# State-space scan: state tile stored position-major with an extra shifted row, and the matmuls, scan steps, half swap and readout that use it

A Trainium2 kernel in Tile, reviewed for correctness before it was run.

## The reference

~~~python
import math
import jax, jax.numpy as jnp
from jax import lax
import numpy as np
D_MODEL = 1024
BATCH = 1
SEQ = 2048
DEPTH = 1
GRID_W = 64
CTX_LEN = 256
SSM_WIDTH = D_MODEL // 2
SSM_GROUP = 16
SSM_GROUPS = SSM_WIDTH // SSM_GROUP
SSM_STATE = 64
CONV_WIDTH = D_MODEL
CONV_K = 31
FFN_HIDDEN = ((8 * D_MODEL // 3 + 255) // 256) * 256
N_MOD = 6
W_IN_COLS = SSM_WIDTH + 2 * CONV_WIDTH + 2 * D_MODEL
EPS = 1e-6
STEP_MIN = 1e-3
STEP_MAX = 1e-1
POS_BASE = 10000.0
kernel_name = 'hybrid_s5_conformer_dit_block'
def _rmsnorm(x, g):
    x32 = x.astype(jnp.float32)
    y = x32 * lax.rsqrt(jnp.mean(x32 * x32, axis=-1, keepdims=True) + EPS)
    return (y * g.astype(jnp.float32)).astype(x.dtype)
def _layernorm(x, g, b):
    x32 = x.astype(jnp.float32)
    mu = jnp.mean(x32, axis=-1, keepdims=True)
    xc = x32 - mu
    var = jnp.mean(xc * xc, axis=-1, keepdims=True)
    y = xc * lax.rsqrt(var + EPS) * g.astype(jnp.float32) + b.astype(jnp.float32)
    return y.astype(x.dtype)
def _modulate(x, g, shift, scale):
    return _rmsnorm(x, g) * (1 + scale) + shift
def _pos2d(rows, cols, dim, dtype):
    q = dim // 4
    omega = 1.0 / (POS_BASE ** (jnp.arange(q, dtype=jnp.float32) / q))
    r = jnp.repeat(jnp.arange(rows, dtype=jnp.float32), cols)[:, None] * omega
    cl = jnp.tile(jnp.arange(cols, dtype=jnp.float32), rows)[:, None] * omega
    return jnp.concatenate([jnp.sin(r), jnp.cos(r), jnp.sin(cl), jnp.cos(cl)], axis=-1).astype(dtype)
def _s5_discretize(lam_re, lam_im, log_step, b_re, b_im):
    lam_re = lam_re.astype(jnp.float32)
    lam_im = lam_im.astype(jnp.float32)
    b_re = b_re.astype(jnp.float32)
    b_im = b_im.astype(jnp.float32)
    dt = jnp.exp(log_step.astype(jnp.float32))[:, None]
    mag = jnp.exp(lam_re * dt)
    ang = lam_im * dt
    lb_re = mag * jnp.cos(ang)
    lb_im = mag * jnp.sin(ang)
    num_re = lb_re - 1.0
    num_im = lb_im
    den = lam_re * lam_re + lam_im * lam_im
    f_re = (num_re * lam_re + num_im * lam_im) / den
    f_im = (num_im * lam_re - num_re * lam_im) / den
    bt_re = f_re[..., None] * b_re - f_im[..., None] * b_im
    bt_im = f_re[..., None] * b_im + f_im[..., None] * b_re
    return lb_re, lb_im, bt_re, bt_im
def _scan_combine(e1, e2):
    a1r, a1i, b1r, b1i = e1
    a2r, a2i, b2r, b2i = e2
    return (a2r * a1r - a2i * a1i,
            a2r * a1i + a2i * a1r,
            a2r * b1r - a2i * b1i + b2r,
            a2r * b1i + a2i * b1r + b2i)
def _s5_states(u, lb_re, lb_im, bt_re, bt_im, h0, reverse):
    b, n, _ = u.shape
    ug = u.astype(jnp.float32).reshape(b, n, SSM_GROUPS, SSM_GROUP)
    bu_re = jnp.einsum('bngc,gpc->bngp', ug, bt_re)
    bu_im = jnp.einsum('bngc,gpc->bngp', ug, bt_im)
    if h0 is not None:
        h0_re, h0_im = h0
        edge = n - 1 if reverse else 0
        bu_re = bu_re.at[:, edge].add(lb_re * h0_re - lb_im * h0_im)
        bu_im = bu_im.at[:, edge].add(lb_re * h0_im + lb_im * h0_re)
    a_re = jnp.broadcast_to(lb_re, bu_re.shape)
    a_im = jnp.broadcast_to(lb_im, bu_im.shape)
    _, _, h_re, h_im = lax.associative_scan(_scan_combine, (a_re, a_im, bu_re, bu_im), reverse=reverse, axis=1)
    return h_re, h_im
def _s5_readout(h_re, h_im, c_re, c_im):
    b, n = h_re.shape[:2]
    y = jnp.einsum('bngp,gcp->bngc', h_re, c_re) - jnp.einsum('bngp,gcp->bngc', h_im, c_im)
    return y.reshape(b, n, SSM_WIDTH)
def _s5_bidirectional(u_lat, u_ctx, lam_re, lam_im, log_step, b_re, b_im, c_re, c_im, ctx_out):
    y_lat = []
    y_ctx = []
    for direction, reverse in ((0, False), (1, True)):
        lb_re, lb_im, bt_re, bt_im = _s5_discretize(lam_re[direction], lam_im[direction], log_step[direction], b_re[direction], b_im[direction])
        cr = c_re[direction].astype(jnp.float32)
        ci = c_im[direction].astype(jnp.float32)
        hc_re, hc_im = _s5_states(u_ctx, lb_re, lb_im, bt_re, bt_im, None, reverse)
        edge = 0 if reverse else -1
        h0 = (hc_re[:, edge], hc_im[:, edge])
        hl_re, hl_im = _s5_states(u_lat, lb_re, lb_im, bt_re, bt_im, h0, reverse)
        y_lat.append(_s5_readout(hl_re, hl_im, cr, ci))
        if ctx_out:
            y_ctx.append(_s5_readout(hc_re, hc_im, cr, ci))
    y_lat_sum = y_lat[0] + y_lat[1]
    y_ctx_sum = (y_ctx[0] + y_ctx[1]) if ctx_out else None
    return y_lat_sum, y_ctx_sum
def _mixer(p, y_ssm, ssm_d, w_glu, w_proj_a, dw_kernel, dw_bias, cn_g, cn_b, w_proj_b, w_out):
    o1 = SSM_WIDTH
    o2 = o1 + 2 * CONV_WIDTH
    o3 = o2 + D_MODEL
    u_a = p[..., :o1]
    v = p[..., o1:o2]
    g_a = p[..., o2:o3]
    g_b = p[..., o3:]
    ya = y_ssm.astype(u_a.dtype) + ssm_d * u_a
    ya = jax.nn.gelu(ya)
    ya = ya * jax.nn.sigmoid(ya @ w_glu)
    vb = v[..., :CONV_WIDTH] * jax.nn.sigmoid(v[..., CONV_WIDTH:])
    vb = lax.conv_general_dilated(vb, dw_kernel[:, None, :], window_strides=(1,),
                                  padding=((CONV_K // 2, CONV_K // 2),),
                                  dimension_numbers=('NWC', 'WIO', 'NWC'),
                                  feature_group_count=CONV_WIDTH) + dw_bias
    vb = jax.nn.silu(_layernorm(vb, cn_g, cn_b))
    merged = jax.nn.sigmoid(g_a) * (ya @ w_proj_a) + jax.nn.sigmoid(g_b) * (vb @ w_proj_b)
    return merged @ w_out
def _swiglu(h, wg, wu, wd):
    return (jax.nn.silu(h @ wg) * (h @ wu)) @ wd
def setup_inputs(seed: int = 0) -> dict:
    key = jax.random.key(seed)
    ks = jax.random.split(key, 32)
    f32 = jnp.float32
    def nrm(k, shape, scale):
        return jax.random.normal(k, shape, f32) * scale
    G, P, CH = SSM_GROUPS, SSM_STATE, SSM_GROUP
    lam_im_base = (jnp.pi * jnp.arange(P, dtype=f32))
    return {
        'x': nrm(ks[0], (BATCH, SEQ, D_MODEL), 1.0),
        'c': nrm(ks[1], (BATCH, D_MODEL), 1.0),
        'ctx': nrm(ks[2], (BATCH, CTX_LEN, D_MODEL), 1.0),
        'c_ctx': nrm(ks[3], (D_MODEL,), 1.0),
        'w_mod': nrm(ks[4], (DEPTH, D_MODEL, N_MOD * D_MODEL), 0.5 * D_MODEL ** -0.5),
        'b_mod': nrm(ks[5], (DEPTH, N_MOD * D_MODEL), 0.02),
        'norm1_g': 1.0 + nrm(ks[6], (DEPTH, D_MODEL), 0.05),
        'norm2_g': 1.0 + nrm(ks[7], (DEPTH, D_MODEL), 0.05),
        'w_in': nrm(ks[8], (DEPTH, D_MODEL, W_IN_COLS), D_MODEL ** -0.5),
        'ssm_lam_re': -0.5 + nrm(ks[9], (DEPTH, 2, G, P), 0.01),
        'ssm_lam_im': lam_im_base + nrm(ks[10], (DEPTH, 2, G, P), 0.01),
        'ssm_log_step': jax.random.uniform(ks[11], (DEPTH, 2, G), f32, math.log(STEP_MIN), math.log(STEP_MAX)),
        'ssm_b_re': nrm(ks[12], (DEPTH, 2, G, P, CH), (2 * CH) ** -0.5),
        'ssm_b_im': nrm(ks[13], (DEPTH, 2, G, P, CH), (2 * CH) ** -0.5),
        'ssm_c_re': nrm(ks[14], (DEPTH, 2, G, CH, P), (2 * P) ** -0.5),
        'ssm_c_im': nrm(ks[15], (DEPTH, 2, G, CH, P), (2 * P) ** -0.5),
        'ssm_d': nrm(ks[16], (DEPTH, SSM_WIDTH), 1.0),
        'w_glu': nrm(ks[17], (DEPTH, SSM_WIDTH, SSM_WIDTH), SSM_WIDTH ** -0.5),
        'w_proj_a': nrm(ks[18], (DEPTH, SSM_WIDTH, D_MODEL), SSM_WIDTH ** -0.5),
        'dw_kernel': nrm(ks[19], (DEPTH, CONV_K, CONV_WIDTH), CONV_K ** -0.5),
        'dw_bias': nrm(ks[20], (DEPTH, CONV_WIDTH), 0.02),
        'conv_norm_g': 1.0 + nrm(ks[21], (DEPTH, CONV_WIDTH), 0.05),
        'conv_norm_b': nrm(ks[22], (DEPTH, CONV_WIDTH), 0.02),
        'w_proj_b': nrm(ks[23], (DEPTH, CONV_WIDTH, D_MODEL), CONV_WIDTH ** -0.5),
        'w_out': nrm(ks[24], (DEPTH, D_MODEL, D_MODEL), D_MODEL ** -0.5),
        'w_ffn_gate': nrm(ks[25], (DEPTH, D_MODEL, FFN_HIDDEN), D_MODEL ** -0.5),
        'w_ffn_up': nrm(ks[26], (DEPTH, D_MODEL, FFN_HIDDEN), D_MODEL ** -0.5),
        'w_ffn_down': nrm(ks[27], (DEPTH, FFN_HIDDEN, D_MODEL), FFN_HIDDEN ** -0.5),
        'norm_f_g': 1.0 + nrm(ks[28], (D_MODEL,), 0.05),
    }
def reference(x, c, ctx, c_ctx, w_mod, b_mod, norm1_g, norm2_g, w_in,
              ssm_lam_re, ssm_lam_im, ssm_log_step, ssm_b_re, ssm_b_im, ssm_c_re, ssm_c_im, ssm_d,
              w_glu, w_proj_a, dw_kernel, dw_bias, conv_norm_g, conv_norm_b, w_proj_b, w_out,
              w_ffn_gate, w_ffn_up, w_ffn_down, norm_f_g):
    n_lat = x.shape[1]
    rows = n_lat // GRID_W
    x = x + _pos2d(rows, GRID_W, D_MODEL, x.dtype)[None]
    for l in range(DEPTH):
        last = l == DEPTH - 1
        mod = jax.nn.silu(c) @ w_mod[l] + b_mod[l]
        sh1, sc1, g1, sh2, sc2, g2 = jnp.split(mod[:, None, :], N_MOD, axis=-1)
        mod_c = jax.nn.silu(c_ctx) @ w_mod[l] + b_mod[l]
        csh1, csc1, cg1, csh2, csc2, cg2 = jnp.split(mod_c, N_MOD, axis=-1)
        h = _modulate(x, norm1_g[l], sh1, sc1)
        hc = _modulate(ctx, norm1_g[l], csh1, csc1)
        p = h @ w_in[l]
        pc = hc @ (w_in[l][:, :SSM_WIDTH] if last else w_in[l])
        y_lat, y_ctx = _s5_bidirectional(p[..., :SSM_WIDTH], pc[..., :SSM_WIDTH],
                                         ssm_lam_re[l], ssm_lam_im[l], ssm_log_step[l],
                                         ssm_b_re[l], ssm_b_im[l], ssm_c_re[l], ssm_c_im[l],
                                         not last)
        mix_params = (ssm_d[l], w_glu[l], w_proj_a[l], dw_kernel[l], dw_bias[l],
                      conv_norm_g[l], conv_norm_b[l], w_proj_b[l], w_out[l])
        x = x + g1 * _mixer(p, y_lat, *mix_params)
        x = x + g2 * _swiglu(_modulate(x, norm2_g[l], sh2, sc2), w_ffn_gate[l], w_ffn_up[l], w_ffn_down[l])
        if not last:
            ctx = ctx + cg1 * _mixer(pc, y_ctx, *mix_params)
            ctx = ctx + cg2 * _swiglu(_modulate(ctx, norm2_g[l], csh2, csc2), w_ffn_gate[l], w_ffn_up[l], w_ffn_down[l])
    return _rmsnorm(x, norm_f_g)
_drawn_inputs = setup_inputs
def setup_inputs(seed=0):
    import zlib
    import numpy as np
    out = dict(_drawn_inputs(seed))
    spreads = {}
    factors = {'ctx': 64.0,
     'c_ctx': 64.0,
     'b_mod': 3.768,
     'norm1_g': 8.0,
     'norm2_g': 4.405,
     'ssm_lam_re': 64.0,
     'ssm_lam_im': 64.0,
     'ssm_log_step': 64.0,
     'ssm_b_re': 64.0,
     'ssm_b_im': 64.0,
     'ssm_c_re': 64.0,
     'ssm_c_im': 64.0,
     'w_glu': 3.436,
     'dw_bias': 8.0,
     'conv_norm_g': 8.0,
     'conv_norm_b': 26.541}
    for name, (base, spread) in spreads.items():
        noise = np.random.default_rng([zlib.crc32(name.encode()), seed]).standard_normal(out[name].shape)
        drawn = base * np.exp(spread * noise) if base else spread * noise
        out[name] = __import__('jax').numpy.asarray(drawn.astype(out[name].dtype))
    for name, factor in factors.items():
        out[name] = (out[name] * factor).astype(out[name].dtype)
    return out
~~~

## The kernel before

This version passed the check below.

Parts that the change does not touch are left out, as marked.

~~~python
import math
from contextlib import ExitStack
import numpy as np
import concourse.bass as bass
import concourse.tile as tile
from concourse import mybir
F32 = mybir.dt.float32
F32R = mybir.dt.float32r
BF16 = mybir.dt.bfloat16
I32 = mybir.dt.int32
AF = mybir.ActivationFunctionType
OP = mybir.AluOpType
PSUM = bass.MemoryType.PSUM
DRAM = bass.MemoryType.DRAM
D = 1024
N = 2048
GRID_W = 64
EPS = 1e-6
HALF = 1024
NCH = 32 + 256
NU = 8
MAGIC = 12582912.0
RATE = (0.75, 0.65, 0.61, 0.53, 0.56)
CREDIT = 3.0
W_BUILD, W_NORM, W_MOD = 4, 4, 20
W_IN, W_SWAP, W_OUT = 2, 6, 2
LAG = 4
G_EARLY = 14
DESCRIPTORS = 8192
GAP_L, GAP_V, GAP_R = 1440, 1792, 2016
class Kernel:
    def __init__(self, tc, A, out, ctx):
        self.tc = tc
        self.nc = tc.nc
        self.A = A
        self.out = out
        self.ctx = ctx
        self.uid = 0
        self.bgq = []
# ... lines 40 to 42 left out
    def nm(self, s):
        self.uid += 1
        return f"{s}_{self.uid}"
    def bg(self, gen, first=False, wait=0):
        e = [gen, self.sub + wait]
        self.bgq.insert(0 if first else len(self.bgq), e)
        return e
    def step(self, e):
        tok = next(e[0], None)
        if tok is None:
            self.bgq.remove(e)
            return False
        if isinstance(tok, tuple):
            e[1] = self.sub + tok[0]
        else:
            self.credit -= tok
        return True
    def tick(self):
        self.sub += 1
# ... lines 62 to 66 left out
    def behind(self, ins, lag=1):
        cur = self.nc.cur_bb.bb.instructions
        n = 0
        for i in reversed(cur):
            if i is not ins.ins and i.engine == ins.ins.engine:
                n += 1
                if n == lag:
                    self.tc.add_manual_dep(
# ... lines 75 to 80 left out
    def order(self, ins, prev):
        self.tc.add_manual_dep(
            ins.ins,
            prev.ins.name,
            mybir.DependencyInfo(mybir.DependencyClass.NoSync, mybir.DependencyReason.DATA),
            reason="order",
# ... lines 87 to 93 left out
    def t4(self, dt=F32, shape=(128, 1024), name="t"):
        return self.tp.tile(list(shape), dt, tag="t", name=self.nm(name))
    def slot(self, which, dt=F32R, shape=(128, 1024), name="s"):
        pool = self.pp if which == "P" else self.qp
        return pool.tile(list(shape), dt, tag="s" + which, name=self.nm(name))
    def mm(self, shape=(128, 1024)):
        return self.psm.tile(list(shape), F32, tag="mm", name=self.nm("mm"))
    def ms(self, shape=(128, 512)):
        return self.pss.tile(list(shape), F32, tag="ms", name=self.nm("ms"))
    def newton(self, pool, ms_ap, n):
        nc = self.nc
        v = pool.tile([128, 8], F32, tag="nv", name=self.nm("nv"))[:, 0:n]
        t = pool.tile([128, 8], F32, tag="nt", name=self.nm("nt"))[:, 0:n]
        y = pool.tile([128, 8], F32, tag="ny", name=self.nm("ny"))[:, 0:n]
# ... lines 108 to 115 left out
    def wload(self, src, ahead=True, raw=None):
        nc = self.nc
        K, C = src.shape
        kt = K // 128
        with self.tc.high_priority() if ahead else ExitStack():
            if raw is None:
                raw = self.wraw(src)
            hi = self.wp.tile([128, kt, C], F32R, tag="hi", name=self.nm("hi"))
            nc.scalar.activation(hi, raw, AF.Copy)
            lo = self.wp.tile([128, kt, C], F32R, tag="lo", name=self.nm("lo"))
            nc.vector.tensor_tensor(lo, raw, hi.bitcast(F32), op=OP.subtract)
        self.dve()
        return hi, lo
    def wraw(self, src):
        K, C = src.shape
        raw = self.wp.tile([128, K // 128, C], F32, tag="raw", name=self.nm("raw"))
        self.nc.sync.dma_start(raw, src.rearrange("(k p) c -> p k c", p=128))
        return raw
    def gemm(self, ps, w, c0, mhi, mlo, width=1024, blocks=None):
# ... lines 135 to 139 left out
        for b in blocks or range(nb):
            for k in range(kt):
                for j, (wt, mv) in enumerate(((whi, mhi), (whi, mlo), (wlo, mhi))):
                    nc.tensor.matmul(
                        ps[:, b * bw : (b + 1) * bw],
                        wt[:, k, c0 : c0 + 128],
# ... lines 146 to 150 left out
    def split(self, full, hi, lo):
        nc = self.nc
        nc.scalar.activation(hi, full, AF.Copy)
        nc.vector.tensor_tensor(lo, full, hi.bitcast(F32), op=OP.subtract)
    def gap(self, name, size, side=None):
        pool = self.ctx.enter_context(self.tc.tile_pool(name=name, bufs=1, side=side))
        self.nc.gpsimd.memset(pool.tile([128, size // 4], F32, name=name), 0.0)
    def setup(self):
        tc, nc, A, ctx = self.tc, self.nc, self.A, self.ctx
        self.cp = ctx.enter_context(tc.tile_pool(name="const", bufs=1))
        self.small = ctx.enter_context(tc.tile_pool(name="small", bufs=2))
        self.gap("gapl", GAP_L)
        self.gap("gapr", GAP_R, side="right")
        self.wp = ctx.enter_context(tc.tile_pool(name="wp", bufs=2))
        self.tp = ctx.enter_context(tc.tile_pool(name="tp", bufs=4))
        self.psm = ctx.enter_context(tc.tile_pool(name="psm", bufs=3, space=PSUM))
        self.pss = ctx.enter_context(tc.tile_pool(name="pss", bufs=2, space=PSUM))
        self.dp = ctx.enter_context(tc.tile_pool(name="dram", bufs=1, space=DRAM))
        cp, dp = self.cp, self.dp
        dt = lambda shape, name: dp.tile(shape, F32, name=name, tag=name)
# ... lines 171 to 182 left out
        self.ident = cp.tile([128, 128], F32, name="ident")
        nc.sync.dma_start(self.ident, A["ident"])
        crow = cp.tile([16, 128], F32, name="crow")
        nc.scalar.dma_start(crow[0:8, :], A["c"].rearrange("o (r p) -> (o r) p", p=128))
        nc.scalar.dma_start(crow[8:16, :], A["c_ctx"].rearrange("(r p) -> r p", p=128))
        self.onesm = cp.tile([128, 128], F32, name="onesm")
        nc.vector.memset(self.onesm, 1.0 / D)
        ps = self.ms([128, 2, 8])
        nc.tensor.transpose(ps.rearrange("p w k -> p (w k)"), crow, self.ident[0:16, 0:16])
        self.sc = cp.tile([128, 8, 2], F32, name="sc")
        nc.scalar.activation(self.sc.rearrange("p k w -> p w k"), ps, AF.Silu)
    def vectors(self):
# ... lines 195 to 204 left out
        ps = self.ms([128, 88])
        nc.tensor.transpose(ps, rows, self.ident[0:88, 0:88])
        self.vec = cp.tile([128, 88], F32, name="vec")
        nc.vector.tensor_copy(self.vec, ps)
        self.dwk = cp.tile([128, 8, 31], F32, name="dwk")
# ... lines 210 to 212 left out
        for k in range(8):
            nc.tensor.transpose(ps[:, k, :], dwr[:, k * 128 : (k + 1) * 128], self.ident[0:31, 0:31])
        nc.vector.tensor_copy(self.dwk, ps)
        self.sh1 = cp.tile([128, 8, 2], F32, name="sh1")
        self.s1 = cp.tile([128, 8, 2], F32, name="s1")
        self.mod2 = cp.tile([128, 32], F32, name="mod2")
        self.s2 = cp.tile([128, 8], F32, name="s2")
# ... lines 220 to 232 left out
    def mod_first(self, bp, mid):
        nc = self.nc
        cs = bp.tile([128, 8, 2, 2], F32R, tag="cs", name="cs")
        with self.tc.high_priority():
            nc.scalar.activation(cs[:, :, 0, :], self.sc, AF.Copy)
            nc.vector.tensor_tensor(cs[:, :, 1, :], self.sc, cs[:, :, 0, :].bitcast(F32), op=OP.subtract)
        acc = [self.mm([2, 1024]), self.mm([4, 1024])]
        for k in range(8):
# ... lines 241 to 243 left out
            for hh in (1, 0):
                w = self.wm[k, hh]
                if hh:
                    hi = self.wp.tile([128, 1024], F32R, tag="hi", name=self.nm("mhi"))
                    lo = self.wp.tile([128, 1024], F32R, tag="lo", name=self.nm("mlo"))
# ... lines 249 to 253 left out
                for b in range(2):
                    bs = slice(b * 512, (b + 1) * 512)
                    for x in parts:
                        with self.tc.high_priority():
                            nc.tensor.matmul(acc[hh][:, bs], c, x[:, bs], start=(k == 0 and x is parts[0]), stop=(k == 7 and x is parts[-1]))
        with self.tc.high_priority():
            ps = self.ms([128, 48])
            rows = [self.t4(shape=(4, 1024), name="mrow") for _ in range(2)]
            nc.vector.tensor_copy(rows[0][0:2, :], acc[0])
            nc.scalar.activation(rows[1], acc[1], AF.Copy)
            for m in range(8):
                nc.tensor.transpose(ps[:, 16 + 4 * m : 20 + 4 * m], rows[1][:, m * 128 : (m + 1) * 128], self.ident[0:4, 0:4])
            for m in range(8):
                nc.tensor.transpose(ps[:, 2 * m : 2 * m + 2], rows[0][0:2, m * 128 : (m + 1) * 128], self.ident[0:2, 0:2])
            shift = ps[:, 0:16].rearrange("p (k a) -> p k a", a=2)
            scale = ps[:, 16:48].rearrange("p (k a b) -> p k a b", a=2, b=2)
            b = self.vcol["b_mod"]
            bias = self.vec[:, b : b + 16].unsqueeze(2).to_broadcast([128, 16, 2])
            nc.vector.tensor_tensor(self.s1, scale[:, :, 1, :], bias[:, 8:16, :], op=OP.add)
            nc.vector.tensor_tensor(self.s1, self.s1, scale[:, :, 0, :], op=OP.add)
            g = self.vcol["norm1_g"]
            gb = self.vec[:, g : g + 8].unsqueeze(2).to_broadcast([128, 8, 2])
            nc.vector.scalar_tensor_tensor(self.s1, self.s1, 1.0, gb, op0=OP.add, op1=OP.mult)
            last = nc.vector.tensor_tensor(self.sh1, shift, bias[:, 0:8, :], op=OP.add)
        return last
    def mod_rest(self, vp):
        nc, A = self.nc, self.A
        for g in range(4):
            acc = vp.tile([128, HALF], F32, tag="csum", name=self.nm("mr"))
            for k in range(8):
# ... lines 284 to 286 left out
                if k == 0:
                    nc.scalar.activation(acc, w, AF.Copy, scale=self.sc[:, k, 0:1])
                else:
                    nc.vector.scalar_tensor_tensor(acc, w, self.sc[:, k, 0:1], acc, op0=OP.mult, op1=OP.add)
# ... lines 291 to 293 left out
            for m in range(8):
                nc.tensor.matmul(ps[:, m : m + 1], acc[:, m * 128 : (m + 1) * 128], self.onesm[:, 0:1], start=True, stop=True)
            b = self.vcol["b_mod"] + 16 + 8 * g
            nc.vector.scalar_tensor_tensor(self.mod2[:, g * 8 : g * 8 + 8], ps, float(D), self.vec[:, b : b + 8], op0=OP.mult, op1=OP.add)
# ... lines 298 to 302 left out
    def norm_stat(self, sp, tiles, pos, res, posr=None):
        nc, A = self.nc, self.A
        nt = len(tiles)
        ss = self.small.tile([128, nt], F32, tag="ss", name=self.nm("ss"))
        for i, (xt, t) in enumerate(tiles):
            if pos:
                if posr is not None:
                    sel = sp.tile([32, 128], F32R, tag="nf", name=self.nm("sel"), bufs=2)
                    nc.vector.tensor_copy(sel.rearrange("r (h j) -> r h j", h=2), self.ident[0:32, 2 * t : 2 * t + 2].unsqueeze(2).to_broadcast([32, 2, 64]))
                    pr = self.ms()
                    for p, q in enumerate(posr):
                        nc.tensor.matmul(pr, sel, q, start=(p == 0), stop=(p == 1))
                else:
                    pr = sp.tile([128, 512], F32, tag="nf", name=self.nm("pr"), bufs=2)
# ... lines 317 to 320 left out
            junk = sp.tile([128, 1024], BF16, tag="xts", name=self.nm("junk"), bufs=2)
# ... lines 322 to 331 left out
        row = sp.tile([128, 256], F32, tag="row", name=self.nm("row"))
        nc.scalar.activation(row, ps[:, 0 : nt * 128], AF.Copy)
        res.append(row)
    def norm_turn(self, sp, tiles, row, pos, k, dst):
        nc = self.nc
        W = len(tiles) * 128
# ... lines 338 to 343 left out
    def norm_spill(self, sp, tiles, k, ps=None):
        nc = self.nc
        W = len(tiles) * 128
        if ps is None:
            ps = self.ms()
            for i, (xt, t) in enumerate(tiles):
                nc.tensor.transpose(ps[:, i * 128 : (i + 1) * 128], xt[:, k * 128 : (k + 1) * 128], self.ident)
        tok = tiles[0][1] * 128
        st = sp.tile([128, 512], F32, tag="xts", name=self.nm("xts"), bufs=2)[:, 0:W]
        nc.scalar.activation(st, ps[:, 0:W], AF.Copy)
        nc.gpsimd.dma_start(self.d_xt[k, :, tok : tok + W], st)
    def norm_go(self, sp, tiles, row, which, hi, lo, col0, pos):
        nc = self.nc
        W = len(tiles) * 128
        for k in range(8):
            f = sp.tile([128, 512], F32, tag="nf", name=self.nm("nf"), bufs=2)[:, 0:W]
# ... lines 360 to 363 left out
            nc.scalar.activation(f, f, AF.Identity, bias=b, scale=s)
            nc.scalar.activation(h, f, AF.Copy)
            nc.vector.tensor_tensor(l, f, h.bitcast(F32), op=OP.subtract)
            yield 0.4
            yield (2,)
    def norm_first(self, sp, xn, hi, lo, col0):
        nc = self.nc
        late = None
        for k in range(9):
            if k < 8:
                ps = self.mm([128, 512]) if k % 2 else self.ms()
                for i in range(4):
                    nc.tensor.transpose(ps[:, i * 128 : (i + 1) * 128], xn[i][:, k * 128 : (k + 1) * 128], self.ident)
                f = sp.tile([128, 512], F32, tag="nf" if k % 2 else "xts", name=self.nm("nf"), bufs=2)
                s, b = self.s1[:, k, 0:1], self.sh1[:, k, 0:1]
# ... lines 379 to 396 left out
    def build_prep(self, bp, xq):
        nc, A = self.nc, self.A
        v = nc.vector
        TT, TS, STT = v.tensor_tensor, v.tensor_scalar, v.scalar_tensor_tensor
        sm = lambda n: bp.tile([128, 32], F32, name=n, tag=n)
        ld = bp.tile([32, 3, 128], F32, name="ld", tag="Zs")
        nc.scalar.dma_start(ld[:, 0, :], A["ssm_lam_re"][0].rearrange("d (r g) p -> (d r) (g p)", g=2))
        nc.scalar.dma_start(ld[:, 1, :], A["ssm_lam_im"][0].rearrange("d (r g) p -> (d r) (g p)", g=2))
        ls = bp.tile([32, 2], F32, name="ls")
        nc.scalar.dma_start(ls, A["ssm_log_step"][0].rearrange("d (r g) -> (d r) g", g=2))
        v.tensor_copy(ld[:, 2, :].rearrange("q (g p) -> q g p", g=2), ls.unsqueeze(2).to_broadcast([32, 2, 64]))
        ps = self.ms([128, 96])
        for i in range(3):
            nc.tensor.transpose(ps[:, i * 32 : (i + 1) * 32], ld[:, i, :], self.ident[0:32, 0:32])
        prm = bp.tile([128, 96], F32, name="prm")
        v.tensor_copy(prm, ps)
        lr, li, lst = prm[:, 0:32], prm[:, 32:64], prm[:, 64:96]
        Ct = bp.tile([128, 2, 32, 16], F32, name="Ct")
        for r, nme in enumerate(("ssm_c_re", "ssm_c_im")):
# ... lines 416 to 423 left out
            for q in range(4):
                nc.tensor.transpose(ps[:, q * 128 : (q + 1) * 128], Cr[:, q].rearrange("k g p -> k (g p)"), self.ident)
            v.tensor_copy(Ct[:, r].rearrange("p a c -> p (a c)"), ps)
            yield (0,)
        dsk = bp.tile([32, 16], F32, name="dsk")
        dsr = bp.tile([16, 32], F32, name="dsr")
        nc.scalar.dma_start(dsr, A["ssm_d"][0].rearrange("(r q) -> r q", q=32))
        ps = self.ms([32, 16])
        nc.tensor.transpose(ps, dsr, self.ident[0:16, 0:16])
        v.tensor_copy(dsk, ps)
        eye = bp.tile([32, 16], F32, name="eye")
# ... lines 435 to 479 left out
        L = bp.tile([128, 2, 9, 32], F32, name="L")
# ... lines 481 to 484 left out
        tw = bp.tile([128, 8, 32], F32, name="tw")
        def cmul(T, base, lo_, n, dst):
            br = T[:, 0, base : base + 1, :].to_broadcast([128, n, 32])
            bi = T[:, 1, base : base + 1, :].to_broadcast([128, n, 32])
            xr, xi = T[:, 0, lo_ : lo_ + n, :], T[:, 1, lo_ : lo_ + n, :]
            yr, yi = T[:, 0, dst : dst + n, :], T[:, 1, dst : dst + n, :]
            w = tw[:, 0:n, :]
            TT(yr, xr, br, op=OP.mult)
# ... lines 493 to 507 left out
        Ax = bp.tile([128, 2, 6, 32], F32, name="Ax")
# ... lines 509 to 512 left out
        for pl, (ri, sg) in enumerate(((0, 1.0), (1, -1.0), (1, 1.0))):
            AT = xq("AT", F32, (128, NU, 13, 2, n))
            for d in range(2):
                for T, c0, c1 in ((At, 0, 8), (Ax, 8, 13)):
                    src = T[:, ri, c0 - c1 :, d * 16 : d * 16 + 16]
                    TS(AT[:, :, c0:c1, d, :], src.rearrange("p i (u n) -> p u i n", n=n), sg, None, op0=OP.mult)
            nc.gpsimd.dma_start(self.d_a[:, :, pl * 13 * 2 * n : (pl + 1) * 13 * 2 * n].rearrange("u p x -> p u x"), AT.rearrange("p u b c d -> p u (b c d)"))
        fr, fi = sm("fr"), sm("fi")
        TT(ea, lr, lr, op=OP.mult)
# ... lines 522 to 535 left out
        Bt = bp.tile([128, 2, 32, 16], F32, name="Bt")
        for r, nme in enumerate(("ssm_b_re", "ssm_b_im")):
            nc.scalar.dma_start(Br[:, r], A[nme][0].rearrange("d (r g) p c -> (g p) (d r) c", g=2))
        frb, fib = (x.unsqueeze(2).to_broadcast([128, 32, 16]) for x in (fr, fi))
        tb = bp.tile([128, 32, 16], F32, name="tb", tag="Zs")
        TT(Bt[:, 0], Br[:, 0], frb, op=OP.mult)
# ... lines 542 to 546 left out
        BD = bp.tile([128, 2, 2, 2, 32], F32, name="BD")
# ... lines 548 to 550 left out
    def build(self, bp, p0):
        nc = self.nc
        v = nc.vector
        TT, STT = v.tensor_tensor, v.scalar_tensor_tensor
        L, Bt, Ct, dsk, eye, BD = self.bs
        n = 2
        Zs = bp.tile([32, n, 240], F32, name=self.nm("Zs"), tag="Zs")
        CR = []
        for d in range(2):
            pd = d * 16 + p0
            lv = lambda r, e, w: L[:, r, e, pd : pd + n].rearrange("p j n -> p n j").unsqueeze(3).to_broadcast([128, n, w, 16])
            bc = lambda T, r, w: T[:, r, pd : pd + n, :].unsqueeze(2).to_broadcast([128, n, w, 16])
            wk = lambda t, w: bp.tile([128, n, 9, 16], F32, tag=t, name=self.nm(t))[:, :, 0:w, :]
            e = slice(7, None, -1) if d == 0 else slice(0, 8)
            Lr, Li, Bbr, Bbi = lv(0, e, 8), lv(1, e, 8), bc(Bt, 0, 8), bc(Bt, 1, 8)
            a, b, t, t2 = wk("wr", 8), wk("wi", 8), wk("wt", 8), wk("wu", 8)
            TT(a, Lr, Bbr, op=OP.mult)
            TT(t, Li, Bbi, op=OP.mult)
            TT(b, Lr, Bbi, op=OP.mult)
            TT(a, a, t, op=OP.subtract)
            TT(t2, Li, Bbr, op=OP.mult)
            TT(b, b, t2, op=OP.add)
            yield 2.4
            yield (W_BUILD,)
            for i in range(n):
                pr = p0 + i
                ps = self.ms([128, 2, 2, 64])
                for r, x in enumerate((a, b)):
                    nc.tensor.transpose(ps[:, r].rearrange("k g p -> k (g p)"), x[:, i].rearrange("p j c -> p (j c)"), self.ident)
                st = bp.tile([128, 2, 2, 64], F32, tag="st", name=self.nm("st"))
                nc.scalar.activation(st, ps.rearrange("k r g p -> k g r p"), AF.Copy)
                nc.sync.dma_start(self.d_in[d, 2 * pr : 2 * pr + 2].rearrange("g k m -> k g m"), st.rearrange("k g r p -> k g (r p)"))
                yield (1,)
            e = slice(0, 9) if d == 0 else slice(8, None, -1)
            Lr, Li, Cbr, Cbi = lv(0, e, 9), lv(1, e, 9), bc(Ct, 0, 9), bc(Ct, 1, 9)
            t, t2 = wk("wt", 9), wk("wu", 9)
            cr, ci = wk(f"cr{d}", 9), wk(f"ci{d}", 9)
            TT(cr, Lr, Cbr, op=OP.mult)
            TT(t, Li, Cbi, op=OP.mult)
            TT(ci, Lr, Cbi, op=OP.mult)
            TT(cr, cr, t, op=OP.subtract)
            TT(t2, Li, Cbr, op=OP.mult)
            STT(ci, ci, -1.0, t2, op0=OP.mult, op1=OP.subtract)
            o0 = 1 if d == 0 else 0
            for r, x in enumerate((cr, ci)):
                nc.sync.dma_start(self.d_out[r, d, :, p0 : p0 + n, :], x[:, :, o0 : o0 + 8].rearrange("p n j c -> p n (j c)"))
            for r in range(2):
                nc.scalar.activation(BD[0:64, d, :, r, 0:16], Bt[0:64, r, pd : pd + n, :], AF.Copy)
                nc.scalar.activation(BD[64:128, d, :, r, 16:32], Bt[64:128, r, pd : pd + n, :], AF.Copy)
            CR.append((cr, ci))
            yield 2.6
        yield (W_BUILD,)
        for i in range(n):
            pz = self.ms([32, 2, 128])
            for d in range(2):
                for r in range(2):
                    nc.tensor.matmul(pz[:, d, :], BD[:, d, i, r, :], CR[d][r][:, i, d : d + 8].rearrange("p j c -> p (j c)"), start=(r == 0), stop=(r == 1))
            zs = Zs[:, i]
            nc.scalar.activation(zs[:, 0:112], pz[:, 1, 0:112], AF.Copy)
            nc.scalar.activation(zs[:, 128:240], pz[:, 0, 16:128], AF.Copy)
            STT(zs[:, 112:128], eye, dsk[:, p0 + i : p0 + i + 1], pz[:, 0, 0:16], op0=OP.mult, op1=OP.add)
            TT(zs[:, 112:128], zs[:, 112:128], pz[:, 1, 112:128], op=OP.add)
# ... lines 613 to 616 left out
    def ssm_load(self, sp, u):
# ... lines 618 to 621 left out
        q, g0 = (2 * p0) // 8, (2 * p0) % 8
        U = sp.tile([128, ng, 320], F32, tag="U", name=self.nm("U"), bufs=3)
        for i in range(ng):
            g = g0 + i
            nc.sync.dma_start(U[:, i, :], self.d_u[q, g * 16 : (g + 1) * 16].rearrange("c j s -> j c s"))
        IN = sp.tile([128, 2, ng, 128], F32, tag="IN", name=self.nm("IN"), bufs=3)
        for d in range(2):
            nc.sync.dma_start(IN[:, d], self.d_in[d, 2 * p0 : 2 * p0 + ng].rearrange("g k m -> k g m"))
        AT = sp.tile([128, 3, 13, 2, n], F32, tag="AT", name=self.nm("AT"), bufs=3)
        nc.sync.dma_start(AT.rearrange("p a b c d -> p (a b c d)"), self.d_a[u])
        return U, IN, AT
    def ssm_unit(self, sp, u, ld):
        nc = self.nc
        n = 16 // NU
        ng = 2 * n
        p0 = u * n
        q, g0 = (2 * p0) // 8, (2 * p0) % 8
        U, IN, AT = ld
        S = sp.tile([128, 2, n, 2, NCH], F32, tag="S", name=self.nm("S"))
        yield (1,)
        for i in range(ng):
            for d in range(2):
                ps = self.ms([128, NCH])
                rhs = U[:, i, 0:NCH] if d == 0 else U[:, i, 319:31:-1]
                nc.tensor.matmul(ps, IN[:, d, i, :], rhs, start=True, stop=True)
                pa, pb = (0, 64) if i % 2 == 0 else (64, 128)
                for r in range(2):
                    nc.scalar.activation(S[pa:pb, d, i // 2, r, :], ps[r * 64 : (r + 1) * 64, :], AF.Copy)
                yield (W_IN, 1) if i == ng - 1 and d else (W_IN,)
        TT = nc.vector.tensor_tensor
        OUT = sp.tile([128, 2, n, 2, 128], F32, tag="OUT", name=self.nm("OUT"))
        for r in range(2):
            for d in range(2):
                for g in range(2):
                    nc.sync.dma_start(OUT[r * 64 : (r + 1) * 64, d, :, g, :], self.d_out[r, d, g * 64 : (g + 1) * 64, p0 : p0 + n, :])
        Z = sp.tile([128, n, 2, 128], F32, tag="Z", name=self.nm("Z"))
        for j in range(8):
            for g in range(2):
                nc.sync.dma_start(Z[j * 16 : (j + 1) * 16, :, g, :], self.d_zi[j, g * 16 : (g + 1) * 16, p0 : p0 + n, :])
        Sv = S.rearrange("p d n r (m i) -> p (d n) r m i", i=8)
        dn = 2 * n
        a_r = lambda i, m: AT[:, 0, i].rearrange("p d n -> p (d n)").unsqueeze(2).unsqueeze(3).to_broadcast([128, dn, 2, m])
        a_i = lambda i, m: AT[:, 1:3, i].rearrange("p r d n -> p (d n) r").unsqueeze(3).to_broadcast([128, dn, 2, m])
        t1 = sp.tile([128, dn, 2, 36], F32, tag="sa", name=self.nm("sa"))
        t2 = sp.tile([128, dn, 2, 36], F32, tag="sb", name=self.nm("sb"))
        for i in range(1, 8):
            prev = Sv[:, :, :, :, i - 1]
            TT(t1, prev, a_r(0, 36), op=OP.mult)
            TT(t2, prev[:, :, ::-1, :], a_i(0, 36), op=OP.mult)
            TT(Sv[:, :, :, :, i], Sv[:, :, :, :, i], t1, op=OP.add)
            TT(Sv[:, :, :, :, i], Sv[:, :, :, :, i], t2, op=OP.add)
            yield 1.5
        E = Sv[:, :, :, :, 7]
        for lv in range(6):
            s = 1 << lv
            w = 36 - s
            TT(t1[:, :, :, 0:w], E[:, :, :, 0:w], a_r(7 + lv, w), op=OP.mult)
            TT(t2[:, :, :, 0:w], E[:, :, ::-1, 0:w], a_i(7 + lv, w), op=OP.mult)
            TT(E[:, :, :, s:36], E[:, :, :, s:36], t1[:, :, :, 0:w], op=OP.add)
            TT(E[:, :, :, s:36], E[:, :, :, s:36], t2[:, :, :, 0:w], op=OP.add)
            yield 1.1
        for d in range(2):
            for j in range(n):
                x = d * n + j
                f1 = sp.tile([128, 2, 35, 7], F32, tag="fa", name=self.nm("fa"))
                f2 = sp.tile([128, 2, 35, 7], F32, tag="fb", name=self.nm("fb"))
                dst = Sv[:, x, :, 1:36, 0:7]
                ar = AT[:, 0:1, 0:7, d, j].unsqueeze(2).to_broadcast([128, 2, 35, 7])
                ai = AT[:, 1:3, 0:7, d, j].unsqueeze(2).to_broadcast([128, 2, 35, 7])
                TT(f1, Sv[:, x, :, 0:35, 7].unsqueeze(3).to_broadcast([128, 2, 35, 7]), ar, op=OP.mult)
                TT(f2, Sv[:, x, ::-1, 0:35, 7].unsqueeze(3).to_broadcast([128, 2, 35, 7]), ai, op=OP.mult)
                TT(dst, dst, f1, op=OP.add)
                TT(dst, dst, f2, op=OP.add)
                yield 2.35
        for d in range(2):
            sw = sp.tile([64, n, NCH], F32, tag="fa" if d == 0 else "fb", name=self.nm("sw"))
            nc.scalar.activation(sw, S[64:128, d, :, 0, :], AF.Copy)
            nc.scalar.activation(S[64:128, d, :, 0, :], S[0:64, d, :, 1, :], AF.Copy)
            nc.scalar.activation(S[0:64, d, :, 1, :], sw, AF.Copy)
        yield (W_SWAP,)
        for i in range(ng):
            j, g2 = i // 2, i % 2
            ps = self.ms([128, 256])
            nc.tensor.matmul(ps, Z[:, j, g2, :], U[:, i, 32:288], start=True, stop=False)
            nc.tensor.matmul(ps, OUT[:, 0, j, g2, :], S[:, 0, j, g2, 31:287], start=False, stop=False)
            nc.tensor.matmul(ps, OUT[:, 1, j, g2, :], S[:, 1, j, g2, 286:30:-1], start=False, stop=True)
            y = sp.tile([128, 256], F32, tag="y", name=self.nm("y"), bufs=2)
            nc.scalar.activation(y, ps, AF.Copy)
            g = g0 + i
            nc.gpsimd.dma_start(self.d_y[q, g * 16 : (g + 1) * 16].rearrange("c j s -> j c s"), y)
            yield (W_OUT,)
    def ssm(self, sp):
        live, nxt = [], 0
        lds = [self.ssm_load(sp, u) for u in range(2)]
        yield (8,)
        while live or nxt < NU:
            while len(live) < 2 and nxt < NU:
                live.append([self.ssm_unit(sp, nxt, lds[nxt]), 0, False])
                nxt += 1
                if nxt >= 2 and nxt < NU:
                    lds.append(self.ssm_load(sp, nxt))
            for e in sorted(live, key=lambda e: e[2]):
                if e[1] > self.sub:
                    continue
                tok = next(e[0], None)
                if tok is None:
# ... lines 728 to 731 left out
                else:
                    e[2] = True
                    yield tok
                break
            else:
                yield (max(1, min(e[1] for e in live) - self.sub),)
    def u_evac(self, ps, m, half):
        nc = self.nc
        with self.tc.high_priority():
            if half is None:
                ut = self.t4(shape=(128, 8, 32), name="ut")
                nc.scalar.activation(ut, ps[:, 0:256].rearrange("p (s j) -> p j s", j=8), AF.Copy)
                nc.gpsimd.dma_start(self.d_u[m, :, :, 0:32], ut)
                nc.gpsimd.dma_start(self.d_u[m, :, :, 288:320], ut)
            else:
                ut = self.t4(shape=(128, 8, 128), name="ut")
                nc.scalar.activation(ut, ps.rearrange("p (s j) -> p j s", j=8), AF.Copy)
                nc.gpsimd.dma_start(self.d_u[m, :, :, 32 + half * 128 : 160 + half * 128], ut)
    def wcols(self, c0, ahead=True):
        return self.wload(self.A["w_in"][0, :, c0 : c0 + 128], ahead)
    def v_first(self, ws):
# ... lines 753 to 790 left out
    def conv(self, vp, ft, hf, csum):
        nc = self.nc
        W = HALF if hf else HALF - 15
        x = vp.tile([128, HALF + 30], F32, tag="cin", name=self.nm("cin"), bufs=2)
# ... lines 795 to 800 left out
        a = vp.tile([128, HALF], F32, tag="acc", name=self.nm("acc"), bufs=3)[:, 0:W]
        b = vp.tile([128, HALF], F32, tag="acc", name=self.nm("acc"), bufs=3)[:, 0:W]
        K = lambda i: self.dwk[:, ft, i : i + 1]
        nc.scalar.activation(a, x[:, 0:W], AF.Identity, scale=K(0), bias=self.V("dw_bias", ft))
        nc.scalar.activation(b, x[:, 1 : W + 1], AF.Copy, scale=K(1))
        for i in range(2, 31):
            t = a if i % 2 == 0 else b
# ... lines 808 to 810 left out
        if ft == 0:
            nc.scalar.activation(csum[:, 0:W], a, AF.Copy)
        else:
            nc.vector.tensor_tensor(csum[:, 0:W], csum[:, 0:W], a, op=OP.add)
        nc.gpsimd.dma_start(self.d_cv[ft, :, hf * HALF : hf * HALF + W], a)
        yield 2.4
    def conv_edge(self, vp, csum):
        nc = self.nc
        TT = nc.vector.tensor_tensor
        t = vp.tile([128, HALF + 30], F32, tag="cin", name=self.nm("edge"), bufs=2)
        x = t[:, 0:360].rearrange("p (f t) -> p f t", f=8)
        nc.sync.dma_start(x, self.d_vp[:, :, HALF - 30 : HALF + 15].rearrange("f p t -> p f t"))
        part = [t[:, 360 + i * 120 : 480 + i * 120].rearrange("p (f t) -> p f t", f=8) for i in range(4)]
        acc, pr = part[0:2], part[2:4]
        c = self.vcol["dw_bias"]
        for i in range(31):
            k = self.dwk[:, :, i : i + 1].to_broadcast([128, 8, 15])
            if i == 1:
                TT(acc[1], x[:, :, i : i + 15], k, op=OP.mult)
                continue
            TT(pr[i % 2], x[:, :, i : i + 15], k, op=OP.mult)
            prev = self.vec[:, c : c + 8].unsqueeze(2).to_broadcast([128, 8, 15]) if i == 0 else acc[i % 2]
            TT(acc[i % 2], pr[i % 2], prev, op=OP.add)
            yield 0.5
        a, t = acc[0], acc[1]
# ... lines 836 to 840 left out
    def rstd_small(self, sq, n=8):
        nc = self.nc
        ps = self.ms([128, 8])[:, 0:n]
        for j in range(n):
            nc.tensor.matmul(ps[:, j : j + 1], sq[:, j * 128 : (j + 1) * 128], self.onesm[:, 0:1], start=True, stop=True)
        return self.newton(self.small, ps, n)
    def rstd_row(self, rstd, n=8, ps=None):
        nc = self.nc
        ps = self.mm() if ps is None else ps
        for j in range(n):
            dg = self.small.tile([128, 128], F32, tag="dgr", name=self.nm("dgr"), bufs=2)
            nc.vector.tensor_scalar(dg, self.ident, rstd[:, j : j + 1], float(D), op0=OP.mult, op1=OP.mult)
            yield 0.2
            nc.tensor.matmul(ps[:, j * 128 : (j + 1) * 128], self.onesm, dg, start=True, stop=True)
        return ps
    def stage_b(self, hf, S1, S2):
# ... lines 857 to 899 left out
    def conv_stat(self, vp, hf, csum, res):
        nc = self.nc
        hs = slice(hf * HALF, (hf + 1) * HALF)
        acc = lambda n: vp.tile([128, HALF], F32, tag="acc", name=self.nm(n), bufs=3)
        mean, vs, row = acc("mean"), acc("vs"), acc("row")
        ps = self.mm()
        for b in range(2):
            nc.tensor.matmul(ps[:, b * 512 : (b + 1) * 512], self.onesm, csum[:, b * 512 : (b + 1) * 512], start=True, stop=True)
        nc.scalar.activation(mean, ps, AF.Copy)
        yield (6,)
        for k in range(8):
            c = vp.tile([128, HALF + 30], F32, tag="cin", name=self.nm("cvs"), bufs=2)[:, 0:HALF]
# ... lines 912 to 921 left out
        for j in range(8):
            nc.tensor.matmul(ps[:, j : j + 1], vs[:, j * 128 : (j + 1) * 128], self.onesm[:, 0:1], start=True, stop=True)
        rstd = self.newton(self.small, ps, 8)
        yield 1.5
        yield (8,)
        ps = yield from self.rstd_row(rstd)
        nc.scalar.activation(row, ps, AF.Copy)
        res.append((mean, row))
    def conv_apply(self, vp, hf, S, st, res):
# ... lines 931 to 934 left out
        for k in range(8):
            x = vp.tile([128, HALF + 30], F32, tag="cin", name=self.nm("cva"), bufs=2)[:, 0:HALF]
# ... lines 937 to 969 left out
    def out_proj(self, hf, mg, vp, c0, W, res):
# ... lines 971 to 974 left out
        rs = vp.tile([128, HALF], F32, tag="csum", name=self.nm("rs"))[:, 0:W]
# ... lines 976 to 1065 left out
    def gains(self, vp):
# ... lines 1067 to 1071 left out
        dg = vp.tile([128, HALF], F32, tag="acc", name="gfd", bufs=3)
# ... lines 1073 to 1098 left out
    def final(self, hf, acc, j0, j1):
# ... lines 1100 to 1102 left out
        for j in range(j0, j1):
# ... lines 1104 to 1107 left out
            ss = self.small.tile([128, 1], F32, tag="ssf", name=self.nm("ssf"))
# ... lines 1109 to 1115 left out
    def run(self):
# ... lines 1117 to 1122 left out
        with tc.tile_pool(name="conv", bufs=1) as vp:
            nrm = [vp.tile([128, HALF], F32, tag="acc", name=self.nm("nrm"), bufs=3) for _ in range(3)]
            nrm.append(vp.tile([128, HALF], F32, tag="csum", name="nrm3"))
            self.nc.gpsimd.memset(vp.tile([128, GAP_V // 4], F32, name="gapv"), 0.0)
            pp = tc.tile_pool(name="pp", bufs=16, side="right")
            self.pp = pp.__enter__()
            start = tc.tile_pool(name="start", bufs=1, side="right")
            sp = start.__enter__()
            with tc.tile_pool(name="build", bufs=1) as bp:
                xq = lambda name, dt=F32, shape=(128, 1024): bp.tile(list(shape), dt, tag="xq", name=self.nm(name), bufs=8)
                xt = [(xq("x"), t) for t in range(8)]
                posr = vp.tile([128, HALF + 30], F32, tag="cin", name=self.nm("posr"), bufs=2)[0:32, 0:512]
                nc.scalar.dma_start(posr, A["posr"])
                pt = vp.tile([128, HALF + 30], F32R, tag="cin", name=self.nm("posr"), bufs=2)
# ... lines 1137 to 1139 left out
                self.posc = sp.tile([128, 512], F32, name="posc")
# ... lines 1141 to 1167 left out
                nrm1 = [vp.tile([128, HALF + 30], F32, tag="cin", name=self.nm("nrm"), bufs=2)[:, 0:HALF] for _ in range(2)]
                nrm1 += [self.t4(name="nrm") for _ in range(2)]
                scaled(1, nrm1, last)
                cs0 = vp.tile([128, HALF], F32, tag="csum", name="cs0")
# ... lines 1172 to 1214 left out
            with tc.tile_pool(name="qp", bufs=16, reuse_waits="tile") as self.qp:
# ... lines 1216 to 1233 left out
                with tc.tile_pool(name="ssm", bufs=2, side="right", reuse_waits="tile") as sp:
                    self.rate = RATE[1]
                    es = self.bg(self.ssm(sp), True, wait=8)
                    for u in range(NU):
                        self.v_pair(u, (1,))
# ... lines 1239 to 1242 left out
                with tc.tile_pool(name="pp2", bufs=16, side="right", reuse_waits="tile") as self.pp:
# ... lines 1244 to 1257 left out
    def tail(self, vp, cv, st0, b0):
# ... lines 1259 to 1290 left out
        cs1 = vp.tile([128, HALF], F32, tag="csum", name="cs1")
# ... lines 1292 to 1314 left out
        rs = [vp.tile([128, HALF], F32, tag="acc", name="rsf", bufs=3)[:, 0:512]]
# ... lines 1316 to 1324 left out
_INS = ['x', 'c', 'ctx', 'c_ctx', 'w_mod', 'b_mod', 'norm1_g', 'norm2_g', 'w_in', 'ssm_lam_re', 'ssm_lam_im',
# ... lines 1326 to 1340 left out
def kernel(**inputs):
# ... lines 1342 to 1348 left out
    for n, a in host.items():
        arrays[f"in_{n}_dram"] = a
        aps[n] = nc.dram_tensor(f"in_{n}_dram", a.shape, mybir.dt.from_np(a.dtype), kind="ExternalInput").ap()
    out = nc.dram_tensor("out_0_dram", (1, N, D), F32, kind="ExternalOutput").ap()
# ... lines 1353 to 1357 left out
~~~

## The change

The scan state changes from 288 contiguous time steps per row to rows by position within a chunk of eight, each holding the 36 chunks contiguously, so the vector scan steps run on unit-stride operands. The input matmul streams its moving operand in that order, so PSUM is evacuated straight into rows 1 to 8. An added row 0 holds the end state of the preceding chunk, so the one-step-delayed readout becomes the rectangular slice `0:8, 4:NR`. The output copy restores time order while evacuating PSUM.

~~~diff
--- before.py
+++ after.py
@@ -17,8 +17,9 @@
 GRID_W = 64
 EPS = 1e-6
 HALF = 1024
 NCH = 32 + 256
+NR = NCH // 8
 NU = 8
 MAGIC = 12582912.0
 RATE = (0.75, 0.65, 0.61, 0.53, 0.56)
 CREDIT = 3.0
@@ -636,18 +637,18 @@
         ng = 2 * n
         p0 = u * n
         q, g0 = (2 * p0) // 8, (2 * p0) % 8
         U, IN, AT = ld
-        S = sp.tile([128, 2, n, 2, NCH], F32, tag="S", name=self.nm("S"))
+        S = sp.tile([128, 2, n, 2, 9, NR], F32, tag="S", name=self.nm("S"))
         yield (1,)
         for i in range(ng):
             for d in range(2):
                 ps = self.ms([128, NCH])
                 rhs = U[:, i, 0:NCH] if d == 0 else U[:, i, 319:31:-1]
-                nc.tensor.matmul(ps, IN[:, d, i, :], rhs, start=True, stop=True)
+                nc.tensor.matmul(ps, IN[:, d, i, :], rhs.rearrange("p (m i) -> p i m", i=8), start=True, stop=True)
                 pa, pb = (0, 64) if i % 2 == 0 else (64, 128)
                 for r in range(2):
-                    nc.scalar.activation(S[pa:pb, d, i // 2, r, :], ps[r * 64 : (r + 1) * 64, :], AF.Copy)
+                    nc.scalar.activation(S[pa:pb, d, i // 2, r, 1:9, :].rearrange("p i m -> p (i m)"), ps[r * 64 : (r + 1) * 64, :], AF.Copy)
                 yield (W_IN, 1) if i == ng - 1 and d else (W_IN,)
         TT = nc.vector.tensor_tensor
         OUT = sp.tile([128, 2, n, 2, 128], F32, tag="OUT", name=self.nm("OUT"))
         for r in range(2):
@@ -657,57 +658,59 @@
         Z = sp.tile([128, n, 2, 128], F32, tag="Z", name=self.nm("Z"))
         for j in range(8):
             for g in range(2):
                 nc.sync.dma_start(Z[j * 16 : (j + 1) * 16, :, g, :], self.d_zi[j, g * 16 : (g + 1) * 16, p0 : p0 + n, :])
-        Sv = S.rearrange("p d n r (m i) -> p (d n) r m i", i=8)
+        Sv = S.rearrange("p d n r i m -> p (d n) r i m")
         dn = 2 * n
         a_r = lambda i, m: AT[:, 0, i].rearrange("p d n -> p (d n)").unsqueeze(2).unsqueeze(3).to_broadcast([128, dn, 2, m])
         a_i = lambda i, m: AT[:, 1:3, i].rearrange("p r d n -> p (d n) r").unsqueeze(3).to_broadcast([128, dn, 2, m])
-        t1 = sp.tile([128, dn, 2, 36], F32, tag="sa", name=self.nm("sa"))
-        t2 = sp.tile([128, dn, 2, 36], F32, tag="sb", name=self.nm("sb"))
+        t1 = sp.tile([128, dn, 2, NR], F32, tag="sa", name=self.nm("sa"))
+        t2 = sp.tile([128, dn, 2, NR], F32, tag="sb", name=self.nm("sb"))
         for i in range(1, 8):
-            prev = Sv[:, :, :, :, i - 1]
-            TT(t1, prev, a_r(0, 36), op=OP.mult)
-            TT(t2, prev[:, :, ::-1, :], a_i(0, 36), op=OP.mult)
-            TT(Sv[:, :, :, :, i], Sv[:, :, :, :, i], t1, op=OP.add)
-            TT(Sv[:, :, :, :, i], Sv[:, :, :, :, i], t2, op=OP.add)
+            prev, cur = Sv[:, :, :, i, :], Sv[:, :, :, i + 1, :]
+            TT(t1, prev, a_r(0, NR), op=OP.mult)
+            TT(t2, prev[:, :, ::-1, :], a_i(0, NR), op=OP.mult)
+            TT(cur, cur, t1, op=OP.add)
+            TT(cur, cur, t2, op=OP.add)
             yield 1.5
-        E = Sv[:, :, :, :, 7]
+        E = Sv[:, :, :, 8, :]
         for lv in range(6):
             s = 1 << lv
-            w = 36 - s
+            w = NR - s
             TT(t1[:, :, :, 0:w], E[:, :, :, 0:w], a_r(7 + lv, w), op=OP.mult)
             TT(t2[:, :, :, 0:w], E[:, :, ::-1, 0:w], a_i(7 + lv, w), op=OP.mult)
-            TT(E[:, :, :, s:36], E[:, :, :, s:36], t1[:, :, :, 0:w], op=OP.add)
-            TT(E[:, :, :, s:36], E[:, :, :, s:36], t2[:, :, :, 0:w], op=OP.add)
+            TT(E[:, :, :, s:NR], E[:, :, :, s:NR], t1[:, :, :, 0:w], op=OP.add)
+            TT(E[:, :, :, s:NR], E[:, :, :, s:NR], t2[:, :, :, 0:w], op=OP.add)
             yield 1.1
+        nc.scalar.activation(Sv[:, :, :, 0, 1:NR].rearrange("p x r m -> p (x r) m"), E[:, :, :, 0 : NR - 1].rearrange("p x r m -> p (x r) m"), AF.Copy)
         for d in range(2):
             for j in range(n):
                 x = d * n + j
-                f1 = sp.tile([128, 2, 35, 7], F32, tag="fa", name=self.nm("fa"))
-                f2 = sp.tile([128, 2, 35, 7], F32, tag="fb", name=self.nm("fb"))
-                dst = Sv[:, x, :, 1:36, 0:7]
-                ar = AT[:, 0:1, 0:7, d, j].unsqueeze(2).to_broadcast([128, 2, 35, 7])
-                ai = AT[:, 1:3, 0:7, d, j].unsqueeze(2).to_broadcast([128, 2, 35, 7])
-                TT(f1, Sv[:, x, :, 0:35, 7].unsqueeze(3).to_broadcast([128, 2, 35, 7]), ar, op=OP.mult)
-                TT(f2, Sv[:, x, ::-1, 0:35, 7].unsqueeze(3).to_broadcast([128, 2, 35, 7]), ai, op=OP.mult)
+                f1 = sp.tile([128, 2, 7, NR - 1], F32, tag="fa", name=self.nm("fa"))
+                f2 = sp.tile([128, 2, 7, NR - 1], F32, tag="fb", name=self.nm("fb"))
+                dst = Sv[:, x, :, 1:8, 1:NR]
+                fac = lambda T: T.unsqueeze(3).to_broadcast([128, 2, 7, NR - 1])
+                ent = lambda T: T.unsqueeze(2).to_broadcast([128, 2, 7, NR - 1])
+                TT(f1, ent(Sv[:, x, :, 8, 0 : NR - 1]), fac(AT[:, 0:1, 0:7, d, j].to_broadcast([128, 2, 7])), op=OP.mult)
+                TT(f2, ent(Sv[:, x, ::-1, 8, 0 : NR - 1]), fac(AT[:, 1:3, 0:7, d, j]), op=OP.mult)
                 TT(dst, dst, f1, op=OP.add)
                 TT(dst, dst, f2, op=OP.add)
                 yield 2.35
         for d in range(2):
             sw = sp.tile([64, n, NCH], F32, tag="fa" if d == 0 else "fb", name=self.nm("sw"))
-            nc.scalar.activation(sw, S[64:128, d, :, 0, :], AF.Copy)
-            nc.scalar.activation(S[64:128, d, :, 0, :], S[0:64, d, :, 1, :], AF.Copy)
-            nc.scalar.activation(S[0:64, d, :, 1, :], sw, AF.Copy)
+            part = lambda p, r: S[p : p + 64, d, :, r, 0:8, :].rearrange("p n i m -> p n (i m)")
+            nc.scalar.activation(sw, part(64, 0), AF.Copy)
+            nc.scalar.activation(part(64, 0), part(0, 1), AF.Copy)
+            nc.scalar.activation(part(0, 1), sw, AF.Copy)
         yield (W_SWAP,)
         for i in range(ng):
             j, g2 = i // 2, i % 2
             ps = self.ms([128, 256])
-            nc.tensor.matmul(ps, Z[:, j, g2, :], U[:, i, 32:288], start=True, stop=False)
-            nc.tensor.matmul(ps, OUT[:, 0, j, g2, :], S[:, 0, j, g2, 31:287], start=False, stop=False)
-            nc.tensor.matmul(ps, OUT[:, 1, j, g2, :], S[:, 1, j, g2, 286:30:-1], start=False, stop=True)
+            nc.tensor.matmul(ps, Z[:, j, g2, :], U[:, i, 32:288].rearrange("p (m i) -> p i m", i=8), start=True, stop=False)
+            nc.tensor.matmul(ps, OUT[:, 0, j, g2, :], S[:, 0, j, g2, 0:8, 4:NR], start=False, stop=False)
+            nc.tensor.matmul(ps, OUT[:, 1, j, g2, :], S[:, 1, j, g2, 7::-1, NR - 1 : 3 : -1], start=False, stop=True)
             y = sp.tile([128, 256], F32, tag="y", name=self.nm("y"), bufs=2)
-            nc.scalar.activation(y, ps, AF.Copy)
+            nc.scalar.activation(y.rearrange("p (m i) -> p i m", i=8), ps.rearrange("p (i m) -> p i m", i=8), AF.Copy)
             g = g0 + i
             nc.gpsimd.dma_start(self.d_y[q, g * 16 : (g + 1) * 16].rearrange("c j s -> j c s"), y)
             yield (W_OUT,)
     def ssm(self, sp):
~~~

## The check

The check is the build for the chip, then a run in the instruction-level simulator with its race detector on. The run must end, and the outputs must be finite and agree with the reference within bounds. The ways it can end:

A. it passes
B. a data race: two accesses to the same memory (SBUF, PSUM or DRAM) that nothing orders, a PSUM bank conflict among them
C. a semaphore race: a wait that different increments can meet, or an increment or clear that is not ordered with a wait and can change what the wait sees
D. deadlock or hang: instructions wait on each other for ever, whether the build finds the cycle, the simulator stops, or the run times out
E. NaN or inf turns up in an output or on the way
F. wrong values: finite, but they differ from the reference by more than the check allows
G. a read of memory that was never written or still holds another tile's data, or an access out of bounds
H. the build refuses the kernel: no space, an operand or instruction that the hardware rules do not allow, or a check of the builder such as low-precision accumulation
I. the chip stops the program with an error

## The review, before the run

**Index map.** The old step s = 8m + i now lives at row i + 1, column m.
- The input matmul streams `"p (m i) -> p i m"`, so PSUM column 36i + m holds step 8m + i. The copy into `S[pa:pb, d, i // 2, r, 1:9, :]` keeps that order.
- The forward readout wanted step 31 + 8m + i, which is 8(m + 4) + i − 1. That is row i, column m + 4, with row 0 standing for the previous chunk's end. `0:8, 4:NR` matches.
- The reverse readout wanted 286 − 8m − i. That is row 7 − i, column 35 − m. `7::-1, NR - 1 : 3 : -1` matches.
- `U` is reordered the same way, and the `y` copy undoes it.

**Scan arithmetic.** Row i + 1 takes λ times row i, the end states sit in row 8, and the six levels still use factors 7 to 12. The fix-up on rows 1:8, columns 1:NR uses factors 0:7 times row 8 of the preceding column. It matches the old code, and the broadcast shapes agree at [128, 2, 7, 35].

**Coverage of `S`.** The tile has 9 × 36 = 324 elements per (d, n, r), and 288 come from the PSUM copies into rows 1 to 8. Row 0 has one writer before the swap, the copy into `Sv[:, :, :, 0, 1:NR]`, which writes columns 1 to 35. Nothing writes row 0, column 0. There is no memset of `S`, and the fix-up `dst` starts at row 1, column 1.

**Readers of row 0.**
- The readout matmuls start at column 4 and never touch the missing element.
- The swap does touch it: `part = lambda p, r: S[p : p + 64, d, :, r, 0:8, :]` takes all 36 columns. `nc.scalar.activation(sw, part(64, 0), AF.Copy)` therefore reads row 0, column 0 on partitions 64–127 for both n. The next copy reads `part(0, 1)` on partitions 0–63 with the same hole.
- This happens for both d in every one of the 8 units, starting with unit 0.
- In the old layout the same three copies read a fully written 288-element row.

The values are unused later, so arithmetic would not expose the fault. The read itself is illegal here, though. The ssm pool lies over space used by the pools closed before it, and its own two S slots rotate. Those four bytes thus still belong to an earlier tile, or were never written. Dependencies order the copies but do not initialise the element. This is the place that deserves the least trust.

**Space.** S grows from 9216 to 10368 bytes per partition, twice, so 2304 more. The visible tiles total about 139136 bytes on the left during this phase and about 80480 on the right, including `gapr`. The Trainium skill's SBUF page gives 224 KiB per partition less descriptor scratch. If `DESCRIPTORS = 8192` is that scratch in bytes, 221184 remain and about 1.5 KiB is spare. It is tight but appears to fit.

**Builder rules.** Matmul outputs stay two-dimensional (`ps`) while moving operands become [128, 8, 36] or [128, 8, 32]. Element counts agree at 288 and 256, and both fit one bank of 512 fp32. A strict shape check would refuse this, so a small chance remains. Negative steps and open-ended reverse slices already occur in the version that passed. All merges, `(d n)`, `(x r)` and `(i m)`, have compatible strides.

**Ordering and slots.** The swap's copies and the added row copy run on ScalarE, and the scan runs on VectorE. The framework derives the waits from tile accesses. The number of tiles, tags and PSUM buffers is unchanged, so no new slot cycle appears. No manual semaphore is touched.

**Numerics.** The products and the order of additions in the scan are the same, still in fp32.

Chances: A 9%, B 2%, C 1%, D 1%, E 6%, F 3%, G 71%, H 7%, I 0%.

Forecast: G

## The result

The version read memory that it had not written, or went out of bounds.

~~~text
RuntimeError: Attempt to read data for sbuf tensor S_838_5293 (id: 693) accessed memory that's potentially conflicting with
  - hl_44_196 (line 99, 
~~~

## The repair

A later version passed the same check. Against the failing version:

~~~diff
--- before.py
+++ after.py
@@ -633,18 +633,19 @@
         return U, IN, AT
     def ssm_unit(self, sp, u, ld):
         nc = self.nc
         n = 16 // NU
         ng = 2 * n
         p0 = u * n
         q, g0 = (2 * p0) // 8, (2 * p0) % 8
         U, IN, AT = ld
         S = sp.tile([128, 2, n, 2, 9, NR], F32, tag="S", name=self.nm("S"))
+        nc.gpsimd.memset(S[:, :, :, :, 0, 0:1], 0.0)
         yield (1,)
         for i in range(ng):
             for d in range(2):
                 ps = self.ms([128, NCH])
                 rhs = U[:, i, 0:NCH] if d == 0 else U[:, i, 319:31:-1]
                 nc.tensor.matmul(ps, IN[:, d, i, :], rhs.rearrange("p (m i) -> p i m", i=8), start=True, stop=True)
                 pa, pb = (0, 64) if i % 2 == 0 else (64, 128)
                 for r in range(2):
                     nc.scalar.activation(S[pa:pb, d, i // 2, r, 1:9, :].rearrange("p i m -> p (i m)"), ps[r * 64 : (r + 1) * 64, :], AF.Copy)
~~~

## Why

**The fault.** The new tile is `S = sp.tile([128, 2, n, 2, 9, NR], F32, tag="S", name=self.nm("S"))`, with NR = 36. Each (d, n, r) therefore holds 9 × 36 = 324 elements.

The PSUM copies fill `S[pa:pb, d, i // 2, r, 1:9, :]`, that is rows 1 to 8, 288 elements. Row 0 is filled after the level loop by the copy into `Sv[:, :, :, 0, 1:NR]`, which writes columns 1 to 35. The scan steps and the fix-up write only inside rows 1 to 8. Before the swap nothing writes row 0, column 0.

The half swap then reads rows 0 to 7 with all columns: `part = lambda p, r: S[p : p + 64, d, :, r, 0:8, :].rearrange("p n i m -> p n (i m)")`. Those are 8 × 36 = 288 elements, of which 35 + 7 × 36 = 287 were written. The count equals the old layout's 288, but it is a different set: the PSUM copies filled rows 1 to 8 and the swap takes rows 0 to 7.

**Order of events.** In code order the first read of the hole is `nc.scalar.activation(sw, part(64, 0), AF.Copy)` at d = 0, on partitions 64–127, for both n. The next copy reads the same hole through `part(0, 1)` on partitions 0–63. The printed message does not name the reading instruction. By the code, the swap copies are the only readers of this element: the scan reads rows 1 to 8, and the readout matmuls start at column 4.

**What the bytes held.** The message says the read of `S_838_5293` touched memory conflicting with `hl_44_196 (line 99`. Line 99 of the changed file, counted with the added `NR` line, is the return line of `slot`, so `hl` is a tile of a P or Q slot pool. The P pool opens with `side="right"` before the ssm pool, which is also on the right. An address under the new S tile thus had an earlier owner, and S had never overwritten it at row 0, column 0. The simulator refuses most reads of bytes that still belong to an earlier tile.

**The repair.** Its one new line is `nc.gpsimd.memset(S[:, :, :, :, 0, 0:1], 0.0)`, directly after the tile is allocated. It runs once per unit, so every S tile gets it. It writes row 0, column 0 for all eight (d, n, r) on all partitions. Together with the row-0 copy and the PSUM copies, all 324 elements are then written before the swap. No other line changes.

The repair also narrows the cause. It writes only row 0, column 0, and the version with it passes. The layout, the reordered matmul operands, the reverse slices and the larger tile all stay as they were, so none of them broke the check.

It cures the illegal read: the swap now copies defined data. The value 0.0 plays no part in the result, since after the swap row 0, column 0 is never read by `S[:, 0, j, g2, 0:8, 4:NR]` or `S[:, 1, j, g2, 7::-1, NR - 1 : 3 : -1]`. Half of the memset is more than needed: r = 0 on partitions 0–63 and r = 1 on partitions 64–127 are never read at row 0, column 0. A swap confined to the columns the readout uses would also avoid the read (not run).

**Not settled.** The message is cut off, so it does not show whether further tiles were listed. It does not say which unit `S_838_5293` belongs to. The call that made `hl` and the close of its pool stand in lines left out.

## On a chip

By the code the fault would do no harm to the result on a chip: the swap would copy stale bytes, and the readout matmuls take only columns 4 to 35, so those bytes never reach an output. This rests on the slices in the code; no chip run is shown.

## The review in hindsight

The review named the fault, the lines and the letter. The deciding step was to list the writers of row 0 and then test each reader against them: "Nothing writes row 0, column 0" followed by "The swap does touch it". It did not stop at the readout, which starts at column 4 and would have made the hole look harmless. It also held apart the wrong value, which cannot occur, and the illegal read, which does.

It left open whether the bytes "still belong to an earlier tile, or were never written". The message settles this as the former, with `hl` as the earlier owner. Its remark that the ssm pool lies over space of closed pools rested on lines left out; the message bears it out. Its doubts about space and about the three-dimensional moving operands did not come true, since the repaired version keeps both and passes.

## What to carry to other kernels

When a layout change adds a border row or column, list the writers of the border element by element, then check every reader, including helpers that move a whole block such as a swap or copy. Equal element counts prove nothing: here 288 elements were read, but from rows 0 to 7, where only 287 had been written. An element whose value is never used must still be written before a block copy in SBUF passes over it, because the simulator refuses most reads of bytes that still belong to an earlier tile, such a copy's among them.
